# A change to a kernel

A Trainium2 kernel in Tile. Each change is traced through the code before it is run; then its result is given, and at the end why.

## The inputs

From the reference program:

~~~python
D_MODEL = 1024
BATCH = 1
SEQ = 256
DEPTH = 1
MLA_HEADS = 8
MLA_NOPE = 64
MLA_ROPE = 32
MLA_QK = MLA_NOPE + MLA_ROPE
MLA_V = 64
MLA_W = MLA_HEADS * MLA_V
MLA_Q_RANK = 256
MLA_KV_RANK = 128
ROPE_THETA = 10000.0
Q_BLOCK = 128
RWKV_HEADS = 8
RWKV_N = 64
RWKV_W = RWKV_HEADS * RWKV_N
DECAY_LORA = 64
AAA_LORA = 64
GATE_LORA = 128
MIX_W = MLA_W + RWKV_W
MLA_IN = MLA_Q_RANK + MLA_KV_RANK + MLA_ROPE
RWKV_IN = 3 * RWKV_W + DECAY_LORA + AAA_LORA + GATE_LORA
IN_W = MLA_IN + RWKV_IN
N_GROUPS = 4
EXPERTS_PER_GROUP = 8
N_EXPERTS = N_GROUPS * EXPERTS_PER_GROUP
TOP_K = 2
D_EXPERT = 256
NORM_EPS = 1e-6
LNX_EPS = 64e-5
DEPTH_2 = 2
D_PLE = 256
D_POOL = 512
D_CONV = D_MODEL - D_POOL
POOL_WINDOWS = (2, 4, 8, 16)
N_POOL_GROUPS = len(POOL_WINDOWS)
POOL_GROUP_DIM = D_POOL // N_POOL_GROUPS
CONV_WIDTH = 31
D_IN_PROJ = D_POOL + 2 * D_CONV
D_FF_DENSE = 2816
N_EXPERTS_2 = 8
D_FF_EXPERT = 3584
N_DENSE = (DEPTH_2 + 1) // 2
N_MOE = DEPTH_2 // 2
LN_EPS = 1e-5
def setup_inputs(seed=0):
    out = dict(first_inputs(seed))
    for name, value in second_inputs(seed + 1).items():
        if name != "x":
            out[name + "_2"] = value
    return out
def setup_inputs(seed=0):
    import zlib
    import numpy as np
    out = dict(_drawn_inputs(seed))
    spreads = {}
    factors = {'g_cq': 39.512,
     'rw_k_k': 44.671,
     'rw_k_a': 3.895,
     'rw_lnx_g': 7.944,
     'rw_lnx_b': 34.814,
     'b_group': 39.959,
     'b_expert': 22.173,
     'pool_scale_2': 5.848,
     'conv_b_2': 6.229,
     'conv_ln_g_2': 21.887,
     'conv_ln_b_2': 24.998,
     'g_kn': 16.512,
     'g_ckv': 3.293,
     'g_qn': 3.153,
     'g_mla_out': 6.902,
     'g_ffn': 4.526}
    for name, (base, spread) in spreads.items():
        noise = np.random.default_rng([zlib.crc32(name.encode()), seed]).standard_normal(out[name].shape)
        drawn = base * np.exp(spread * noise) if base else spread * noise
        out[name] = __import__('jax').numpy.asarray(drawn.astype(out[name].dtype))
    for name, factor in factors.items():
        out[name] = (out[name] * factor).astype(out[name].dtype)
    return out
~~~

## The kernel

This version passes the check below. Parts that the changes do not touch are left out, as marked.

~~~python
import math
from contextlib import ExitStack
import concourse.bass as bass
import concourse.tile as tile
from concourse import mybir
from concourse.masks import make_identity
F32 = mybir.dt.float32
F32R = mybir.dt.float32r
I32 = mybir.dt.int32
U32 = mybir.dt.uint32
AF = mybir.ActivationFunctionType
ALU = mybir.AluOpType
AX = mybir.AxisListType
PSUM = bass.MemoryType.PSUM
ADD, SUB, MUL = ALU.add, ALU.subtract, ALU.mult
MAX, MIN, EQ = ALU.max, ALU.min, ALU.is_equal
P = 128
D = 1024
KC = D // P
NT = 2
TOK = 256
NEG = -1.0e30
INV_FREQ = [10000.0 ** (-i / 16.0) for i in range(16)]
# ... lines 24 to 26 left out
TWO_PI_INV = 1.0 / (2.0 * math.pi)
class Kern:
    def __init__(self, nc, tc, ctx):
        self.nc, self.tc, self.ctx = nc, tc, ctx
        self.n = 0
        self.const = ctx.enter_context(tc.tile_pool(name="const", bufs=1))
    def nm(self, s):
        self.n += 1
        return f"{s}_{self.n}"
    def psum(self, ctx, bufs=8, name="ps"):
        return ctx.enter_context(self.tc.tile_pool(name=name, bufs=bufs, space=PSUM))
    def ps(self, pool=None):
        return (pool or self.ps_pool).tile([P, 512], F32, tag="ps", name=self.nm("ps"))
    def t(self, pool, shape, dt=F32, tag=None, bufs=None):
        n = self.nm(tag or "t")
        if tag is None:
            tag = n
        kw = {} if bufs is None else {"bufs": bufs}
        return pool.tile(list(shape), dt, tag=tag, name=n, **kw)
    def c(self, shape, dt=F32):
        return self.t(self.const, shape, dt)
    def base_consts(self):
        nc = self.nc
        self.one = self.c([P, 1])
        nc.vector.memset(self.one, 1.0)
        self.ident = self.c([P, P])
        make_identity(nc, self.ident)
        self.ones_r, self.upper_r = self.c([P, P], F32R), self.c([P, P], F32R)
        nc.vector.tensor_copy(self.ones_r, self.one.to_broadcast([P, P]))
        self.ones = self.ones_r.bitcast(F32)
        nc.gpsimd.affine_select(out=self.upper_r, in_=self.ones, pattern=[[1, P]], compare_op=ALU.is_gt,
                                fill=0.0, base=0, channel_multiplier=-1)
    def stream_pools(self, ctx, raw=6, split=3, side="left"):
        tc = self.tc
        self.raw = ctx.enter_context(tc.tile_pool(name="raw", bufs=raw, reuse_waits="tile", side=side))
        self.spl = ctx.enter_context(tc.tile_pool(name="spl", bufs=split, reuse_waits="tile", side=side))
    def load(self, src, kc, n, room=None, queue=None, parts=1):
        r = self.t(self.raw, [P, kc, n], F32, tag="raw") if room is None else room.rearrange("p (k n) -> p k n", k=kc)
        for i in range(parts):
            o = (slice(None), slice(i * kc // parts, (i + 1) * kc // parts))
            self.loaded = (queue or self.nc.sync).dma_start(r[o], src.rearrange("(k p) n -> p k n", p=P)[o]).ins
        return r
    def split(self, src, shape=None, hi=None, lo=None, parts=1, engine=None):
        nc = self.nc
        if hi is None:
            shape = shape or list(src.shape)
            hi = self.t(self.spl, shape, F32R, tag="whi")
            lo = self.t(self.spl, shape, F32R, tag="wlo")
        parts = min(parts, src.shape[1]) if len(src.shape) > 2 else 1
        n = src.shape[1] // parts
        for i in range(parts):
            o = (slice(None), slice(i * n, (i + 1) * n))
            self.last = [nc.scalar.activation(hi[o], src[o], AF.Copy).ins,
                         (engine or nc.vector).tensor_tensor(lo[o], src[o], hi[o], op=SUB).ins]
        return hi, lo
    def behind(self, after):
        ctx = ExitStack()
        for i in after or ():
            ctx.enter_context(self.tc.issue_after(i))
        return ctx
    def mm3(self, out, a, b, first, last):
        mm = self.nc.tensor.matmul
        mm(out, a[0], b[0], start=first, stop=False)
        mm(out, a[0], b[1], start=False, stop=False)
        return mm(out, a[1], b[0], start=False, stop=last).ins
    def warm(self, func, after=None):
        src = self.one if after is None else after
        o = self.c([P, 1])
        self.nc.scalar.activation(o, src, func, scale=0.0, bias=self.one)
# ... lines 96 to 118 left out
    def rstd(self, pool, ss, n, eps, shape=None):
        nc = self.nc
        v = self.t(pool, list(ss.shape), F32, **(dict(tag="rstd", bufs=4) if ss.shape[1] < P else dict(tag="rstdw", bufs=1)))
        nc.vector.tensor_scalar(v, ss, 1.0 / n, eps, op0=MUL, op1=ADD)
        nc.vector.reciprocal(v, v)
        self.root = nc.scalar.activation(v, v, AF.Sqrt).ins
        return v
    def transpose_rows(self, rows, hi, lo, col=None, bias=None, full=None):
        nc = self.nc
        for c in range(KC):
# ... lines 129 to 139 left out
def mixer1(K, a, x, late, beside):
    nc, tc = K.nc, K.tc
    with ExitStack() as ctx:
        def open_pool(name, bufs=1, side="left"):
            cx = ctx.enter_context(ExitStack())
            p_ = cx.enter_context(tc.tile_pool(name=name, bufs=bufs, reuse_waits="tile", side=side))
            return cx, p_
# ... lines 147 to 150 left out
        tmpA = ctxA.enter_context(tc.tile_pool(name="m1At", bufs=2, reuse_waits="tile"))
        K.stream_pools(ctxA, 4, 3)
        K.ps_pool = K.psum(ctxA)
        T = lambda shape, dt=F32: K.t(pool, shape, dt)
        L = lambda shape, dt=F32: K.t(poolL, shape, dt)
        A = lambda shape, dt=F32: K.t(poolA, shape, dt)
        W = lambda shape, tag, dt=F32, bufs=None: K.t(tmp, shape, dt, tag=tag, bufs=bufs)
        WB = lambda shape, tag, dt=F32, bufs=None: K.t(tmpB, shape, dt, tag=tag, bufs=bufs)
        WC = lambda shape, tag, dt=F32, bufs=None: K.t(tmpC, shape, dt, tag=tag, bufs=bufs)
        WA = lambda shape, tag, dt=F32, bufs=None: K.t(tmpA, shape, dt, tag=tag, bufs=bufs)
# ... lines 161 to 175 left out
        hT = (A([P, KC, TOK], F32R), A([P, KC, TOK], F32R))
        K.transpose_rows(xr, hT[0], hT[1], col=cols["g_mix"])
# ... lines 178 to 242 left out
        def feats(col0, width, each):
            for m in range(width // P):
                if m % 2 == 0:
                    w = K.split(early[0] if col0 == 1952 else w_in(col0 + m * P))
                ps = K.ps()
                for c in range(KC):
                    K.mm3(ps[:, :TOK], tuple(z[:, c, (m % 2) * P:(m % 2 + 1) * P] for z in w),
                          tuple(z[:, c, :] for z in hT), c == 0, c == KC - 1)
                each(m, ps[:, :TOK])
        def shifted(dst, ps, f):
            nc.scalar.activation(dst, ps, AF.Copy, scale=omu[:, f:f + 1])
            nc.vector.scalar_tensor_tensor(dst[:, 1:], ps[:, :TOK - 1], cols["mu"][:, f:f + 1], dst[:, 1:],
                                           op0=MUL, op1=ADD)
# ... lines 256 to 272 left out
        sg = A([P, NT, 512])
# ... lines 274 to 289 left out
        SC = -math.exp(-0.5)
# ... lines 291 to 309 left out
        X = L([P, 4, NT, 6, 64])
        BK = L([P, 4, NT, 4, 64])
# ... lines 312 to 314 left out
        def r_each(m, ps):
            shifted(rr[:, m, :], ps, m)
            nc.vector.tensor_tensor(sl(X, m, 0, 1), nat(rr[:, m, :]), nat(ei[:, m, :]), op=MUL)
# ... lines 318 to 320 left out
        def k_norm():
            if norms:
                m, sq = norms.pop()
                nc.tensor.matmul(kn[32 * m:32 * m + 32, :TOK], bo[:, 48:80], sq, start=True, stop=True)
        def k_each(m, ps):
            k_norm()
            shifted(kr[:, m, :], ps, 4 + m)
            nc.scalar.activation(kk[:, m, :], kr[:, m, :], AF.Copy, scale=cols["k_k"][:, m:m + 1])
            sq = WA([P, TOK], "sq")
            nc.scalar.activation(sq, kk[:, m, :], AF.Square)
            norms.append((m, sq))
            ka = WA([P, TOK], "ka")
            nc.vector.tensor_scalar(ka, ag[:, m, :], cols["k_a"][:, m:m + 1], oka[:, m:m + 1], op0=MUL, op1=ADD)
            nc.vector.tensor_tensor(kr[:, m, :], kr[:, m, :], ka, op=MUL)
            nc.vector.tensor_tensor(sl(BK, m, 1, 2), nat(kr[:, m, :]), nat(ev[:, m, :]), op=MUL)
        feats(928, 512, k_each)
        def v_each(m, ps):
            k_norm()
            f = 8 + m
            for t in range(NT):
                dst = X[:, m, t, 4:6, :].rearrange("p j s -> p (j s)")
                nc.scalar.activation(dst, ps[:, t * P:(t + 1) * P], AF.Copy, scale=omu[:, f:f + 1])
                lo_ = 1 - t
                nc.vector.scalar_tensor_tensor(dst[:, lo_:], ps[:, t * P + lo_ - 1:t * P + P - 1],
                                               cols["mu"][:, f:f + 1], dst[:, lo_:], op0=MUL, op1=ADD)
# ... lines 346 to 370 left out
        def bonus():
            for m in range(4):
                ps = K.ps()
                nc.tensor.matmul(ps[:, :TOK], bo, bon[:, m, :], start=True, stop=True)
                v = X[:, m, :, 4:6, :].rearrange("p t j s -> p t (j s)")
                nc.vector.tensor_tensor(bon[:, m, :].rearrange("p (t s) -> p t s", t=2),
                                        ps[:, :TOK].rearrange("p (t s) -> p t s", t=2), v, op=MUL)
        ctxA.close()
        K.ps_pool = K.psum(ctx, 4, "ps1")
        ps_mla = K.psum(ctx, 4, "ps2")
        ctxC, poolC = open_pool("m1C")
        tmpC = ctxC.enter_context(tc.tile_pool(name="m1Ct", bufs=2, reuse_waits="tile"))
# ... lines 383 to 421 left out
        SCALE = 96 ** -0.5
        out = K.t(poolC, [P, NT, 512])
        K.roots = []
# ... lines 425 to 515 left out
        tmpB = ctxB.enter_context(tc.tile_pool(name="m1Bt", bufs=2, reuse_waits="tile", side="right"))
        hf = lambda j: slice(64 * j, 64 * j + 64)
        HG, GR = [], []
# ... lines 519 to 537 left out
        def level(u, lev):
            o = WB([P, 4, P], "Hl", bufs=6)
            nc.gpsimd.tensor_tensor(o, HG[u[0]][:, 4 * u[1]:4 * u[1] + 4, :],
                                    lmask[:, lev, :].unsqueeze(1).to_broadcast([P, 4, P]), op=MUL)
            return o
        def each4(lhs, rhs, n=P):
            ps = K.ps()
            for h in range(4):
                nc.tensor.matmul(ps[:, h * n:(h + 1) * n], lhs[:, h, :], rhs(h), start=True, stop=True)
            return ps[:, :4 * n].rearrange("p (h s) -> p h s", h=4)
# ... lines 548 to 580 left out
        UV = [K.t(poolB, [P, 512]) for _ in range(4)]
        TPT = K.t(poolB, [P, 4, 4, 64])
        Uv = [K.t(poolB, [P, 8, 64]) for _ in range(NT)]
        for t in range(NT):
# ... lines 585 to 588 left out
            VV = WB([P, 512], "Hl", bufs=6)
# ... lines 590 to 608 left out
        S = None
        for c in range(4):
# ... lines 611 to 649 left out
            if c < 3:
                S = S2
# ... lines 652 to 657 left out
        late_pool = lambda name, bufs: late.enter_context(tc.tile_pool(name=name, bufs=bufs, reuse_waits="tile", side="right"))
        poolD, tmpD = late_pool("m1D", 1), late_pool("m1Dt", 2)
        K.stream_pools(late, 3, 2, "right")
        WD = lambda shape, tag, dt=F32, bufs=None: K.t(tmpD, shape, dt, tag=tag, bufs=bufs)
# ... lines 662 to 715 left out
def iota_row(K, pool, n, base=0, dt=F32):
    nc = K.nc
    it = K.t(pool, [P, n], I32, tag=f"ioti{n}", bufs=1)
    nc.gpsimd.iota(it, pattern=[[1, n]], base=base, channel_multiplier=0)
    o = K.t(pool, [P, n], F32, tag=f"iotf{n}", bufs=1)
    nc.gpsimd.tensor_copy(o, it)
    return o
def top2(K, pool, vals, iota, A):
    nc = K.nc
    n = vals.shape[-1]
    W = lambda shape, tag, dt=F32: K.t(pool, shape, dt, tag=tag, bufs=2)
    m8, i8, f8, o1 = W([P, 8], "m8"), W([P, 8], "i8", U32), W([P, 8], "f8"), W([P, n], "o1")
    nc.vector.max(m8, vals)
    nc.vector.max_index(i8, m8, vals)
    nc.vector.tensor_copy(f8, i8)
    nc.vector.tensor_scalar(o1, iota[:, :n], f8[:, 0:1], None, op0=EQ)
    return m8, f8, nc.vector.scalar_tensor_tensor(A, iota[:, :n], f8[:, 1:2], o1, op0=EQ, op1=ADD).ins
def top2_weights(K, pool, m8, f8, iota, comb, scale=None):
    nc = K.nc
    n = comb.shape[-1]
    W = lambda shape, tag, dt=F32: K.t(pool, shape, dt, tag=tag, bufs=2)
    d, w1, w2, c1 = W([P, 1], "d"), W([P, 1], "w1"), W([P, 1], "w2"), W([P, n], "c1")
# ... lines 738 to 746 left out
    nc.vector.tensor_tensor(comb, comb, c1, op=ADD)
def moe1_small(K, a, pool):
    nc = K.nc
    T = lambda shape: K.t(pool, shape)
    E = 32
# ... lines 752 to 760 left out
def moe1(K, a, x, wpool, small, beside=None, cap=32):
    nc, tc = K.nc, K.tc
    E, F = 32, 256
    with ExitStack() as ctx:
        def open_pool(name, bufs=1):
            return ctx.enter_context(tc.tile_pool(name=name, bufs=bufs, reuse_waits="tile", side="right"))
        pool, tmp, more = open_pool("e1"), open_pool("e1t", 2), open_pool("e1w", 2)
        T = lambda shape, dt=F32: K.t(pool, shape, dt)
        W = lambda shape, tag, dt=F32, bufs=None: K.t(tmp, shape, dt, tag=tag, bufs=bufs)
        wr, br, gp = small
        iota = iota_row(K, pool, 32)
        slots = iota
# ... lines 773 to 810 left out
        A, comb, slot, over = T([P, NT, E], F32R), T([P, NT, E]), T([P, NT, E]), T([P, NT, E])
# ... lines 812 to 840 left out
        def hots(e0):
            h = W([P, NT, 8, 32], "hot", F32R)
            for t in range(NT):
                eq = nc.vector.tensor_tensor(h[:, t], slots.unsqueeze(1).to_broadcast([P, 8, 32]),
                                             slot[:, t, e0:e0 + 8].unsqueeze(2).to_broadcast([P, 8, 32]), op=EQ).ins
            return h.rearrange("p t e s -> p t (e s)"), eq
# ... lines 847 to 904 left out
        acc = [K.ps() for _ in range(4)]
        xg, gu = None, []
        for g in range(8):
            o = (g % 2) * P
            if g % 2 == 0:
# ... lines 910 to 913 left out
                for k in range(KC):
# ... lines 915 to 923 left out
                    else:
                        nc.vector.tensor_scalar(xg[:, k, :], ps[:, :256], gp[:, k:k + 1], None, op0=MUL)
            for e in range(len(gu), min(4 * g + 4 + AHEAD[g], E)):
                w = K.t(more if e % 7 > 4 else wpool, [P, 2, KC, F], F32, tag="gu")
                parts = [w[:, 0], w[:, 1]]
                if e % 8 == 7 and e < 31:
                    parts[0] = K.t(more, [P, KC, F], F32, tag="half", bufs=1)
                for z, n in zip(parts, ("w_gate", "w_up")):
# ... lines 932 to 941 left out
            for k in range(KC):
                for e in range(4):
                    for z, i in wg[e]:
                        to = ps[32 * e:32 * e + 32, i:i + F] if len(wg[e]) > 1 else ps[32 * e:32 * e + 32, :]
                        nc.tensor.matmul(to, xg[:, k, o + 32 * e:o + 32 * e + 32], z[:, k] if len(wg[e]) > 1 else z[:, :, k, :],
                                         start=(k == 0 and i == 0), stop=(k == KC - 1 and i == wg[e][-1][1]))
            sg = W([P, F], "sg", bufs=1)
            nc.scalar.activation(sg, ps[:, :F], AF.Silu)
            hid = W([P, F], "hid", bufs=1)
            nc.vector.tensor_tensor(hid.rearrange("q (k p) -> q p k", k=2), sg.rearrange("q (p k) -> q p k", k=2),
                                    ps[:, F:].rearrange("q (p k) -> q p k", k=2), op=MUL)
            pt = K.ps()
            for k in range(2):
                nc.tensor.transpose(pt[:, k * P:(k + 1) * P], hid[:, k * P:(k + 1) * P], K.ident)
            hT = W([P, 2, P], "hT", bufs=1)
            nc.scalar.activation(hT, pt[:, :256].rearrange("p (k s) -> p k s", k=2), AF.Copy)
            pt = K.ps()
            for t in range(NT):
# ... lines 960 to 966 left out
            for e in range(4):
                r = slice(32 * e, 32 * e + 32)
                nc.vector.tensor_copy(cw[r], ps[r, e:e + 1])
            for h in range(2):
                dh = (W([P, 512], "dhi", F32R, 1), W([P, 512], "dlo", F32R, 1))
                ps = K.ps()
                hs = slice(h * 512, (h + 1) * 512)
                for k in range(2):
                    for e in range(4):
                        nc.tensor.matmul(ps[32 * e:32 * e + 32, :], hT[:, k, 32 * e:32 * e + 32], wd[e][:, k, hs],
                                         start=(k == 0), stop=(k == 1))
                nc.scalar.activation(dh[0], ps, AF.Copy, scale=cw)
                nc.vector.scalar_tensor_tensor(dh[1], ps, cw, dh[0], op0=MUL, op1=SUB)
                for t in range(NT):
                    for z in dh:
                        nc.tensor.matmul(acc[2 * t + h], hotT[:, t * P:(t + 1) * P], z,
                                         start=(g == 0 and z is dh[0]), stop=(g == 7 and z is dh[1]))
        for t in range(NT):
            for h in range(2):
                o = x[:, t, h * 512:(h + 1) * 512]
                nc.vector.tensor_tensor(o, acc[2 * t + h], o, op=ADD)
AHEAD = (0, 2, 2, 2, 2, 2, 3, 0)
ALPHA = 4.0 ** 0.25
PARTS = 4
CV = 1
NV = 3
V4B = 2
WHO = "avapavapavapavap"
ORD = (0, 1, 2, 3)
RAW = 8
class Block2:
    def __init__(self, K, a, x):
        self.K, self.a, self.x = K, a, x
    def room(self, pool, xg_bufs):
        self.pool, self.xg_bufs = pool, xg_bufs
        self.pw = self.T([P, NT, D])
    def phase(self, name, f, *args):
        with self.K.tc.tile_pool(name=name, bufs=2, reuse_waits="tile") as self.tmp:
            f(*args)
    def T(self, shape, dt=F32):
        return self.K.t(self.pool, shape, dt)
    def W(self, shape, tag, dt=F32, bufs=None):
        return self.K.t(self.tmp, shape, dt, tag=tag, bufs=bufs)
    def pair(self, shape=(P, KC, TOK)):
        return tuple(self.K.t(self.pool, list(shape), F32R, tag=tag) for tag in ("xTh", "xTl"))
    def params(self, pool, brief, tmp):
        K, a = self.K, self.a
        row = lambda ap: ap.rearrange("l (n p) -> (l n) p", p=P)
        self.cols = K.columns(pool, [
            ("scale", row(a["pool_scale_2"])), ("cb", row(a["conv_b_2"])), ("lg", row(a["conv_ln_g_2"])),
            ("lb", row(a["conv_ln_b_2"]))] + [
            (f"w{l}", a["conv_w_2"][l, :, 0:P]) for l in range(2)], tmp)
        self.cw = K.columns(brief, [(f"w{l}", a["conv_w_2"][l].rearrange("j (c p) -> (j c) p", p=P)) for l in range(2)], tmp)
        self.taps = [K.t(pool, [P, NV, 8, 4]) for l in range(2)]
        self.id32 = K.t(pool, [P, 32])
    def fill_taps(self):
        K, nc = self.K, self.K.nc
        for l in range(2):
# ... lines 1025 to 1027 left out
            for g in range(4):
                i = slice(32 * g, 32 * g + 32)
                ps = K.ps()
                for r in range(4):
# ... lines 1032 to 1038 left out
        for r in range(4):
            i = slice(32 * r, 32 * r + 32)
            nc.vector.tensor_copy(self.id32[i, :], K.ident[i, i])
    def pads(self):
        K, nc = self.K, self.K.nc
        self.rc = self.W([P, 4, TOK], "rc", bufs=1)
        cnt = iota_row(K, self.tmp, 16, base=1)
        for g in range(4):
            nc.gpsimd.memset(self.rc[:, g, 16:], 1.0 / (2 << g))
            nc.gpsimd.tensor_scalar(self.rc[:, g, :16], cnt, float(2 << g), None, op0=MIN)
        nc.vector.reciprocal(self.rc[:, :, :16], self.rc[:, :, :16])
        self.upad = self.W([P, 4 * (TOK + 16)], "upad", bufs=1).rearrange("p (m t) -> p m t", m=4)
        nc.gpsimd.memset(self.upad[:, :, 0:16], 0.0)
    def rows_T(self, hl, tiles=range(NT)):
        K, nc = self.K, self.K.nc
        for t in tiles:
            for q in range(2):
                ps = K.ps()
                for c in range(4):
                    cc = 4 * q + c
                    nc.tensor.transpose(ps[:, c * P:(c + 1) * P], self.x[:, t, cc * P:(cc + 1) * P], K.ident)
                o = lambda z: z[:, 4 * q:4 * q + 4, t * P:(t + 1) * P]
                K.split(ps.rearrange("p (c t) -> p c t", c=4), hi=o(hl[0]), lo=o(hl[1]))
    def feat(self, hl, wh, m, ps):
        K = self.K
        k0 = 0
        total = sum(w[0].shape[1] for w in wh)
        for w in wh:
            for c in range(w[0].shape[1]):
                K.mm3(ps, tuple(z[:, c, m * P:(m + 1) * P] for z in w), tuple(z[:, k0 + c, :] for z in hl),
                      k0 + c == 0, k0 + c == total - 1)
            k0 += w[0].shape[1]
    def quarter(self, src, q, h):
        return self.K.split(self.K.load(src[q * 512:(q + 1) * 512, h * 512:(h + 1) * 512], 4, 512), parts=PARTS)
    def rows_out(self, hl, src, acc, halves=(0, 1), ahead={}, hook=None, at=0, cols=(0, 1)):
        K = self.K
        after, ws = None, {}
        for q in halves:
            for n, (t, h) in enumerate(((0, 0), (0, 1), (1, 0), (1, 1)) if q or at else ((0, 0), (1, 0), (0, 1), (1, 1))):
# ... lines 1078 to 1089 left out
                if hook and n == at:
                    hook()
                    hook, after = None, K.last
    def norm(self, acc, gname, bname, l, tags=("lng", "lnb"), sizes=(D, D), bufs=1, after=None, gb=None):
        K, nc, a, x = self.K, self.K.nc, self.a, self.x
        gb = gb or [self.W([P, n], tag, bufs=bufs)[:, :D] for tag, n in zip(tags, sizes)]
# ... lines 1096 to 1115 left out
        K, nc, a, x = self.K, self.K.nc, self.a, self.x
# ... lines 1117 to 1151 left out
        def diagonals(m):
            dg = self.W([P, 32, 32], "dg", bufs=2)
            nc.vector.tensor_tensor(dg, self.id32.unsqueeze(1).to_broadcast([P, 32, 32]),
                                    self.taps[l][:, m - CV].rearrange("p q g -> p (q g)").unsqueeze(2).to_broadcast([P, 32, 32]),
                                    op=MUL)
            return dg.rearrange("p (q g) c -> p q g c", q=8)
# ... lines 1158 to 1212 left out
        acc = [[K.ps() for _ in range(2)] for _ in range(NT)]
# ... lines 1214 to 1246 left out
    def ple_part(self, l):
        K = self.K
        w = K.load(self.a["ple_w_2"][l], 2, D)
        if l:
            self.ple_w = K.split(w, parts=PARTS, engine=K.nc.gpsimd)
            return
        hi = [self.W([P, 32, 32], "dg", F32R, 2).rearrange("p q c -> p (q c)") for _ in range(2)]
        lo = [self.W([P, 4 * (TOK + 28)], "v4", F32R, V4B)[:, :D] for _ in range(2)]
        for c in range(2):
            K.split(w[:, c, :], hi=hi[c], lo=lo[c])
        self.ple_w = (hi, lo)
    def ple_rows(self, l):
        K, nc, a = self.K, self.K.nc, self.a
# ... lines 1260 to 1270 left out
    def ple_products(self, t, pT):
        K, nc = self.K, self.K.nc
        of = lambda z, c, i: z[c][:, i] if isinstance(z, list) else z[:, c, i]
        for h in range(2):
            i = slice(h * 512, (h + 1) * 512)
            ps = K.ps()
            for c in range(2):
                K.mm3(ps, tuple(z[:, c, :] for z in pT), tuple(of(z, c, i) for z in self.ple_w), c == 0, c == 1)
            nc.scalar.activation(self.pw[:, t, i], ps, AF.Copy)
    def ple(self, l, out=None):
        K, nc, a, x = self.K, self.K.nc, self.a, self.x
# ... lines 1282 to 1292 left out
        for t, c0, n in ((0, 0, 512), (0, 512, 512), (1, 0, 512)) + (((1, 512, 256), (1, 768, 256)) if l else ((1, 512, 512),)):
# ... lines 1294 to 1301 left out
        K, nc, a = self.K, self.K.nc, self.a
        xT, after = self.xT, self.after
        acc = [[K.ps() for _ in range(2)] for _ in range(NT)]
# ... lines 1305 to 1334 left out
    def moe(self, cap=P):
        K, nc, tc, a, x = self.K, self.K.nc, self.K.tc, self.a, self.x
        E, NS, HALF = 8, 2, P // 2
        MS, R = 1792, 7
        BANKS = ((0, 512), (512, 512), (1024, 512), (1536, 256))
# ... lines 1340 to 1344 left out
        def down_of(e, s, j):
            o = s * MS + j // 4 * (MS // 2)
            rows = a["exp_w2_2"][0, e, o:o + MS // 2, :].rearrange("(p r) d -> p (r d)", r=R)
            return rows[:, j % 4 * MS:(j % 4 + 1) * MS]
# ... lines 1349 to 1361 left out
        nc.gpsimd.tensor_tensor(xs[1][:, 0, :], x[:, 0, :], xs[0][:, 0, :], op=SUB)
        lT = self.W([P, 512], "sg", bufs=1)[:E, :TOK]
        nc.vector.tensor_copy(lT, ps[:E, :TOK])
        lg = K.ps()
# ... lines 1366 to 1369 left out
        A, comb, slot = self.T([P, NT, E], F32R), self.T([P, NT, E]), self.T([P, NT, E])
# ... lines 1371 to 1374 left out
        ps = K.ps()
        nc.tensor.matmul(ps[:, :2 * E], K.upper_r, A.rearrange("p t e -> p (t e)"), start=True, stop=False)
        nc.tensor.matmul(ps[:, E:2 * E], K.ones_r, A[:, 0, :], start=False, stop=True)
        for t in range(NT):
            nc.tensor.matmul(ps[:, 2 * E:3 * E], K.ones_r, A[:, t, :], start=(t == 0), stop=(t == 1))
# ... lines 1380 to 1383 left out
        slots = K.t(self.pool, [P, P], F32, tag=f"ioti{P}", bufs=1)
        nc.gpsimd.tensor_copy(slots.rearrange("p (s i) -> p i s", i=2), iota.rearrange("p (i s) -> p i s", i=2))
        twice = iota[:, :HALF].unsqueeze(1).to_broadcast([P, 2, HALF])
        def gather(e):
            h = self.W([P, NT, P], "hot", F32R)
# ... lines 1389 to 1391 left out
            def fill():
                for k in range(0, KC, 2):
                    ps = K.ps()
                    for i in range(2):
                        for q in range(2):
                            o = (2 * i + q) * P
                            for t in range(NT):
                                nc.tensor.matmul(ps[:, o:o + P], xs[i][:, t, (k + q) * P:(k + q + 1) * P], h[:, t, :],
                                                 start=(t == 0), stop=(t == NT - 1))
                    nc.scalar.activation(g[:, k:k + 2, 0], ps[:, :TOK].rearrange("p (q s) -> p q s", s=P), AF.Copy)
                    nc.vector.tensor_copy(g[:, k:k + 2, 1], ps[:, TOK:].rearrange("p (q s) -> p q s", s=P))
                return g, h
            return fill
        mm = nc.tensor.matmul
        def arms(e, f):
            with tc.If(many[e] > HALF) as c:
                f(False)
            with c.Else():
                f(True)
        def piece(few, rows, w, i, to, first, last, cut):
            if few:
                few_rows = rows.rearrange("p i s -> p (i s)")[:, 0::2]
                n = i.stop - i.start
                for o in range(0, n, 256 if cut else n):
                    m = 256 if cut else n
                    for q in range(2):
                        mm(to[:, o:o + m], few_rows, w[q][:, i.start + o:i.start + o + m], start=first and o == 0 and q == 0, stop=last and o + m == n and q == 1)
            else:
                for q, (a_, b_) in enumerate(((0, 0), (0, 1), (1, 0))):
                    mm(to, rows[:, a_], w[b_][:, i], start=first and q == 0, stop=last and q == 2)
        def up(few, e, g, to, k, w):
            for b, (o, n) in enumerate(BANKS):
                piece(few, g[:, k], w, slice(o, o + n), to[b][:, :n], k == 0, k == KC - 1, b < 2)
        def down(few, s, hT, acc, j, w):
            c0, c, cuts = j % 4 * MS, j % 4 * MS, 0
            while c < c0 + MS:
                c1 = min((c // 512 + 1) * 512, c0 + MS)
                r, h = divmod(c // 512, 2)
                i, to = slice(c - c0, c1 - c0), acc[h][:, c % 512:c % 512 + c1 - c]
                if j < 4:
                    cut = c1 - c == 512 and cuts < 2
                    cuts += cut
                    piece(few, hT[0][:, r], w, i, to, s == 0 and r == 0, s == NS - 1 and r == R - 1, cut)
                else:
                    o = slice(h * HALF, h * HALF + HALF) if few else slice(0, P)
                    mm(to[o], hT[1][:, R + r, ::2 if few else 1], w[0][:, i], start=False, stop=False)
                c = c1
        def turn(few, rows, pt, c0):
            for c in range(c0, min(c0 + 4, 2 * R)):
                z = rows[:, c // R * (MS // 2) + c % R:(c // R + 1) * (MS // 2):R]
                if few:
                    mm(pt[:, (c - c0) * P:(c - c0 + 1) * P], z, both, start=True, stop=True)
                else:
                    nc.tensor.transpose(pt[:, (c - c0) * P:(c - c0 + 1) * P], z, K.ident)
        def transposed(e, h):
            ps = K.ps()
            two = self.W([P, 512], "sg", bufs=1)[:, :TOK].rearrange("p (t q) -> p t q", t=NT)
            for t in range(NT):
                nc.vector.tensor_scalar(two[:, t, :].rearrange("p (i s) -> p i s", i=2), twice, slot[:, t, e:e + 1], None, op0=EQ)
            arms(e, lambda few: [nc.tensor.transpose(ps[:, t * P:(t + 1) * P], two[:, t, :] if few else
                                                     h[:, t, :].bitcast(F32), K.ident) for t in range(NT)])
            hotT = self.W([P, NT, P], "hotT", F32R, 1)
            nc.vector.tensor_copy(hotT, ps[:, :TOK].rearrange("p (t q) -> p t q", t=2))
            return hotT
        def back(d, hotT, t, ps):
            for i in range(2):
                mm(ps, hotT[:, t, :], d[i], start=(i == 0), stop=(i == 1))
            return ps
        def add(e, ps, t, h):
            o = x[:, t, h * 512:(h + 1) * 512]
            nc.vector.scalar_tensor_tensor(o, ps, comb[:, t, e:e + 1], o, op0=MUL, op1=ADD)
        def ended(acc, h, bufs=1):
            return K.split(acc[h], hi=self.W([P, 512], "dh", F32R, 1), lo=self.W([P, 512], "dl", F32R, 1))
        def finish(e, acc, hotT):
            for h in range(2):
                d = ended(acc, h)
                yield
                ps = [back(d, hotT, t, K.ps()) for t in range(NT)]
                for t in range(NT):
                    add(e, ps[t], t, h)
            yield
        def finish_last(e, acc, hotT):
            z = self.W([P, MS], "gs", F32R, 1)
            ds = [ended(acc, 0), K.split(acc[1], hi=z[:, :512], lo=z[:, 512:1024])]
            K.warm(AF.Sqrt, ds[1][0][:, 0:1].bitcast(F32))
            ps = [[back(ds[h], hotT, t, K.ps()) for h in range(2)] for t in range(NT)]
            self.xT = self.pair()
            gb = self.W([P, KC * TOK], "xg0", F32, 1)
            for t in self.norm(None, "ln2_g_2", "ln2_b_2", 1, after=[K.loaded], gb=[gb[:, :D], gb[:, D:2 * D]]):
                if t == 1:
                    self.rows_T(self.xT, (0,))
                if t < NT:
                    with K.behind(K.applied if t else None):
                        for h in range(2):
                            add(e, ps[t][h], t, h)
        def past():
            ps = K.ps()
            n = nc.values_load(mosti[0:1, 0:1], min_val=0, max_val=TOK)
            with tc.If(n > cap):
                b0, b1, b2 = (self.W([P, n], tag, F32, 1) for tag, n in (("xg1", KC * TOK), ("hd", MS), ("hT", MS)))
                g = b0[:, :1024].rearrange("p (k s) -> p k s", k=KC)
                h2 = b0[:, 1024:1280].rearrange("p (t s) -> p t s", t=NT)
                hotT = b0[:, 1280:1536].rearrange("p (t s) -> p t s", t=NT)
                sg = b0[:, 1536:]
                w = b1[:, :1024]
                hd, hT = b1[:, 1024:1536], b2[:, :512]
                sl, cb, ci = self.W([P, NT, E], "fsl", bufs=1), self.W([P, NT, E], "fcb", bufs=1), self.W([P, E], "fci", F32, 1)
                def rows(src, q):
                    nc.gpsimd.dma_start(w.rearrange("p (k n) -> p k n", k=2), src[q * 256:(q + 1) * 256, :].rearrange("(k p) n -> p k n", p=P))
                def half(src):
                    for q in range(4):
                        rows(src, q)
                        for c in range(2):
                            nc.tensor.matmul(ps, g[:, 2 * q + c, :], w[:, c * 512:(c + 1) * 512], start=(q + c == 0), stop=(q + c == 4))
                for r0 in range(cap, TOK, P):
                    nc.vector.tensor_scalar(sl, slot, -float(r0), None, op0=ADD)
                    nc.vector.tensor_copy(cb, comb)
                    nc.vector.tensor_copy(ci, cnt)
                    with tc.For_i(0, E, 1) as e:
# ... lines 1511 to 1513 left out
                        with tc.If(ne_ > r0):
# ... lines 1515 to 1528 left out
                            for s in range(7):
                                i = slice(s * 512, (s + 1) * 512)
                                half(pick("exp_w1_2")[:, i])
                                nc.scalar.activation(sg, ps, AF.Silu)
                                half(pick("exp_w3_2")[:, i])
                                nc.vector.tensor_tensor(hd, sg, ps, op=MUL)
                                for c in range(4):
                                    nc.tensor.transpose(ps[:, c * P:(c + 1) * P], hd[:, c * P:(c + 1) * P], K.ident)
                                nc.vector.tensor_copy(hT, ps)
                                for h in range(2):
                                    for q in range(2):
                                        rows(pick("exp_w2_2")[i, h * 512:(h + 1) * 512], q)
                                        for c in range(2):
                                            cc = 2 * q + c
                                            nc.tensor.matmul(ps, hT[:, cc * P:(cc + 1) * P], w[:, c * 512:(c + 1) * 512],
                                                             start=(cc == 0), stop=(cc == 3))
                                    nc.scalar.activation(sg, ps, AF.Copy)
                                    for t in range(NT):
                                        nc.tensor.matmul(ps, hotT[:, t, :], sg, start=True, stop=True)
                                        o = x[:, t, h * 512:(h + 1) * 512]
                                        nc.vector.scalar_tensor_tensor(o, ps, cb[:, t, 0:1], o, op0=MUL, op1=ADD)
                        for z, shp in ((sl, [P, NT, E]), (cb, [P, NT, E])):
                            s2 = self.W(shp, "fsh", bufs=2)
                            nc.vector.tensor_copy(s2, z)
                            nc.vector.tensor_copy(z[:, :, 0:E - 1], s2[:, :, 1:E])
                        s3 = self.W([P, E], "fs3", bufs=1)
                        nc.vector.tensor_copy(s3, ci)
                        nc.vector.tensor_copy(ci[:, 0:E - 1], s3[:, 1:E])
        fill = gather(0)
        nc.vector.tensor_copy(cnti, cnt)
        def take(n, e, s, k, **how):
            w = K.load(down_of(e, s, k) if n == "down" else up_of(n, e, s, k), 1, MS)
            if n == "down" and k > 3:
                return k, [w[:, 0]]
            b = lambda z: z.rearrange("p k (b q) -> p (k b) q", b=4)
            hl = K.split(b(w), **how)
            return k, [z.rearrange("p b q -> p (b q)") for z in hl]
        jobs = []
        for i in range(E * NS + 1):
            e, s = divmod(i, NS)
            if i < E * NS:
                jobs += [(n, e, s, (q, q + 1)) for n in ("exp_w1_2", "exp_w3_2") for q in range(0, KC, 2)]
            if i:
                jobs += [("down", *divmod(i - 1, NS), ((q, q + 4), (q + 4, q))[(i - 1) % NS]) for q in range(4)]
        taken = {}
        def ahead(n):
            if n < len(jobs) and n not in taken:
                name, e, s, ks = jobs[n]
                taken[n] = [take(name, e, s, k) for k in ks]
        for n in range(2):
            name, e, s, ks = jobs[n]
            taken[n] = []
            for i, k in enumerate(ks):
                with K.behind(rows + self.hot if n or i else None):
                    taken[n].append(take(name, e, s, k, parts=PARTS, engine=None if (n, i) == (1, 0) else nc.gpsimd))
        gs = {0: fill()}
        for t in range(NT):
            with K.behind(K.last):
                top2_weights(K, self.tmp, *tops[t][:2], iota, comb[:, t, :])
                nc.gpsimd.tensor_scalar(x[:, t, :], x[:, t, :], ALPHA, None, op0=MUL)
        most, mosti = self.T([P, 1]), self.T([P, 1], I32)
        nc.vector.tensor_reduce(most, cnt, axis=AX.X, op=MAX)
        nc.vector.tensor_copy(mosti, most)
        many = [nc.values_load(cnti[0:1, e:e + 1], engines=[mybir.EngineType.PE], min_val=0, max_val=TOK,
                               skip_runtime_bounds_check_because="counts of the rows, 0 to 256, made above") for e in range(E)]
        ups, hT, accs, ends = {}, {}, {}, iter(())
        def turned(i, c, pts):
            n = min(4, 2 * R - c) * P
            if c == 0:
                hT[i] = (self.W([P, R, 2, P], "hT", F32R, 1), self.W([P, 2 * R, P], "hd", F32, 1))
            hl, hd = hT[i][0], hT[i][1].rearrange("p c s -> p (c s)")
            o = slice(c * P, c * P + n)
            sg = self.W([P, 512], "sg", bufs=1)
            nc.scalar.activation(sg[:, :n], pts[0][:, :n], AF.Silu)
            nc.vector.tensor_tensor(hd[:, o], sg[:, :n], pts[1][:, :n], op=MUL)
            m = min(n, R * P - c * P)
            if m > 0:
                o = slice(c, c + m // P)
                K.split(hT[i][1][:, o], hi=hl[:, o, 0], lo=hl[:, o, 1])
        def evict(banks, tag):
            z = self.W([P, MS], tag, F32, 1)
            for b, (o, n) in enumerate(BANKS):
                nc.scalar.activation(z[:, o:o + n], banks[b][:, :n], AF.Copy)
            return z
        for n, (name, e, s, ks) in enumerate(jobs):
            ahead(n + 1)
            i = NS * e + s
            tiles = taken.pop(n)
            q = min(ks)
            if name == "down":
                if s == 0 and q == 0:
                    accs[e] = [K.ps() for _ in range(2)]
                if i == E * NS - 1 and q == 0:
                    for c in range(0, 2 * R, 4):
                        pts = [K.ps() for _ in range(2)]
                        arms(e, lambda few: [turn(few, rows, pt, c) for rows, pt in zip(ups[i], pts)])
                        turned(i, c, pts)
                arms(e, lambda few: [down(few, s, hT[i], accs[e], *t) for t in tiles])
                if s == NS - 1 and q == 1:
                    hotT = transposed(e, gs[e][1])
                if s == NS - 1 and q == 3:
                    if e == E - 1:
                        finish_last(e, accs.pop(e), hotT)
                    else:
                        ends = finish(e, accs.pop(e), hotT)
                        next(ends)
                continue
            first = name == "exp_w1_2"
            if (e, s, q, first) == (E - 2, 1, 0, True):
                past()
            if q == 0:
                banks = [K.ps() for _ in range(4)]
            g = gs[e][0]
            before = first and i > 0
            if before:
                pts = [K.ps() for _ in range(2)]
                turns = lambda few: [turn(few, rows, pt, 2 * q) for rows, pt in zip(ups[i - 1], pts)]
                if s == 0:
                    arms(e - 1, turns)
            def f(few):
                if before and s:
                    turns(few)
                for t in tiles:
                    up(few, e, g, banks, *t)
            arms(e, f)
            if before:
                turned(i - 1, 2 * q, pts)
            if q == 6:
                z = evict(banks, "gs" if first else "us")
                ups.setdefault(i, []).append(z)
                if not first and s == NS - 1 and e + 1 < E:
                    gs[e + 1] = gather(e + 1)()
            if first and q in (2, 6):
                next(ends, None)
def whole(tc, a, out):
    nc = tc.nc
    with ExitStack() as ctx:
        K = Kern(nc, tc, ctx)
# ... lines 1667 to 1670 left out
        B = Block2(K, a, x)
        b2c = ctx.enter_context(tc.tile_pool(name="b2c", bufs=1))
        c0 = ctx.enter_context(ExitStack())
        m1c = c0.enter_context(tc.tile_pool(name="m1c", bufs=1))
        with ExitStack() as late:
            small = []
            def beside(tmp):
                B.params(b2c, m1c, tmp)
                small.extend(moe1_small(K, a, m1c))
            w_out = mixer1(K, a, x, late, beside)
            c1 = ctx.enter_context(ExitStack())
            K.ps_pool, K.ps_f = K.psum(c1, 6), K.psum(c1, 2, "psf")
            wpool = c1.enter_context(tc.tile_pool(name="wp", bufs=5, reuse_waits="tile"))
            K.t(wpool, [P, 2, D], F32, tag="dn0", bufs=2)
            w_out()
        moe1(K, a, x, wpool, small, B.fill_taps)
        c1.close()
        c0.close()
        K.ps_pool = K.psum(ctx, name="ps4")
        with ExitStack() as c2:
            pool = c2.enter_context(tc.tile_pool(name="b2", bufs=1, reuse_waits="tile"))
# ... lines 1692 to 1698 left out
            with ExitStack() as c3:
                K.stream_pools(c3, RAW, 4)
                B.phase("moe", B.moe)
            with ExitStack() as c3:
                K.stream_pools(c3, 6, 4)
                B.phase("ple1", B.ple, 1, out)
_INS = ['x', 'positions', 'g_mix', 'w_in', 'g_cq', 'w_uq', 'g_ckv', 'w_uk', 'w_uv', 'g_qn', 'g_kn', 'g_mla_out',
# ... lines 1706 to 1710 left out
_OUT = ((1, 256, 1024), 'float32')
def kernel(**inputs):
# ... lines 1713 to 1717 left out
    for name in _INS:
        a = _np.ascontiguousarray(inputs[name])
        arrays[f"in_{name}_dram"] = a
        args[name] = nc.dram_tensor(f"in_{name}_dram", a.shape, mybir.dt.from_np(a.dtype), kind="ExternalInput").ap()
    dt = mybir.dt.from_np(_np.dtype(_OUT[1]))
    out = nc.dram_tensor("out_0_dram", _OUT[0], dt, kind="ExternalOutput").ap()
# ... lines 1724 to 1728 left out
~~~

## The check

Each version is built for the chip and then run in the instruction-level simulator with its race detector on. The run must end, and the outputs must be finite and agree with the reference within bounds. A version can fail by a data race, a semaphore race, a deadlock, NaN or inf, wrong values, a read of memory that it has not written, or a refusal by the build. The simulator fills memory that was never written with NaN and refuses most reads of bytes that still belong to an earlier tile. Tile gives a tile its slot at its first write; tiles of one tag take their slots in the order in which the code first writes them, while other ready work may be reordered; a deadlock over slots is found when the kernel is built.

## Change 1, to the kernel above

~~~diff
--- before.py
+++ after.py
@@ -993,7 +993,7 @@
 V4B = 2
 WHO = "avapavapavapavap"
 ORD = (0, 1, 2, 3)
-RAW = 8
+RAW = 9
 class Block2:
     def __init__(self, K, a, x):
         self.K, self.a, self.x = K, a, x
@@ -1422,19 +1422,16 @@
         def up(few, e, g, to, k, w):
             for b, (o, n) in enumerate(BANKS):
                 piece(few, g[:, k], w, slice(o, o + n), to[b][:, :n], k == 0, k == KC - 1, b < 2)
-        def down(few, s, hT, acc, j, w):
-            c0, c, cuts = j % 4 * MS, j % 4 * MS, 0
+        def down(few, s, hd, acc, j, w):
+            c0 = c = j % 4 * MS
             while c < c0 + MS:
                 c1 = min((c // 512 + 1) * 512, c0 + MS)
                 r, h = divmod(c // 512, 2)
-                i, to = slice(c - c0, c1 - c0), acc[h][:, c % 512:c % 512 + c1 - c]
-                if j < 4:
-                    cut = c1 - c == 512 and cuts < 2
-                    cuts += cut
-                    piece(few, hT[0][:, r], w, i, to, s == 0 and r == 0, s == NS - 1 and r == R - 1, cut)
-                else:
-                    o = slice(h * HALF, h * HALF + HALF) if few else slice(0, P)
-                    mm(to[o], hT[1][:, R + r, ::2 if few else 1], w[0][:, i], start=False, stop=False)
+                o = slice((r + h) % 2 * HALF, (r + h) % 2 * HALF + HALF) if few else slice(0, P)
+                n = 2 if few else 1
+                mm(acc[h][o, c % 512:c % 512 + c1 - c], hd[:, j // 4 * R + r, ::n], w[0][:, c - c0:c1 - c0],
+                   start=s == 0 and j < 4 and r < n and c % 512 == 0,
+                   stop=s == NS - 1 and j > 3 and r >= R - n and c1 % 512 == 0)
                 c = c1
         def turn(few, rows, pt, c0):
             for c in range(c0, min(c0 + 4, 2 * R)):
@@ -1488,13 +1485,13 @@
             ps = K.ps()
             n = nc.values_load(mosti[0:1, 0:1], min_val=0, max_val=TOK)
             with tc.If(n > cap):
-                b0, b1, b2 = (self.W([P, n], tag, F32, 1) for tag, n in (("xg1", KC * TOK), ("hd", MS), ("hT", MS)))
+                b0, b1 = (self.W([P, n], tag, F32, 1) for tag, n in (("xg1", KC * TOK), ("hd", MS)))
                 g = b0[:, :1024].rearrange("p (k s) -> p k s", k=KC)
                 h2 = b0[:, 1024:1280].rearrange("p (t s) -> p t s", t=NT)
                 hotT = b0[:, 1280:1536].rearrange("p (t s) -> p t s", t=NT)
                 sg = b0[:, 1536:]
                 w = b1[:, :1024]
-                hd, hT = b1[:, 1024:1536], b2[:, :512]
+                hd, hT = b1[:, 1024:1536], self.W([P, 512], "dh", F32, 1)
                 sl, cb, ci = self.W([P, NT, E], "fsl", bufs=1), self.W([P, NT, E], "fcb", bufs=1), self.W([P, E], "fci", F32, 1)
                 def rows(src, q):
                     nc.gpsimd.dma_start(w.rearrange("p (k n) -> p k n", k=2), src[q * 256:(q + 1) * 256, :].rearrange("(k p) n -> p k n", p=P))
@@ -1558,7 +1555,7 @@
         nc.vector.tensor_copy(cnti, cnt)
         def take(n, e, s, k, **how):
             w = K.load(down_of(e, s, k) if n == "down" else up_of(n, e, s, k), 1, MS)
-            if n == "down" and k > 3:
+            if n == "down":
                 return k, [w[:, 0]]
             b = lambda z: z.rearrange("p k (b q) -> p (k b) q", b=4)
             hl = K.split(b(w), **how)
@@ -1569,7 +1566,7 @@
             if i < E * NS:
                 jobs += [(n, e, s, (q, q + 1)) for n in ("exp_w1_2", "exp_w3_2") for q in range(0, KC, 2)]
             if i:
-                jobs += [("down", *divmod(i - 1, NS), ((q, q + 4), (q + 4, q))[(i - 1) % NS]) for q in range(4)]
+                jobs += [("down", *divmod(i - 1, NS), (q, q + 1)) for q in range(0, 8, 2)]
         taken = {}
         def ahead(n):
             if n < len(jobs) and n not in taken:
@@ -1595,16 +1592,10 @@
         def turned(i, c, pts):
             n = min(4, 2 * R - c) * P
             if c == 0:
-                hT[i] = (self.W([P, R, 2, P], "hT", F32R, 1), self.W([P, 2 * R, P], "hd", F32, 1))
-            hl, hd = hT[i][0], hT[i][1].rearrange("p c s -> p (c s)")
-            o = slice(c * P, c * P + n)
+                hT[i] = self.W([P, 2 * R, P], "hd", F32, 1)
             sg = self.W([P, 512], "sg", bufs=1)
             nc.scalar.activation(sg[:, :n], pts[0][:, :n], AF.Silu)
-            nc.vector.tensor_tensor(hd[:, o], sg[:, :n], pts[1][:, :n], op=MUL)
-            m = min(n, R * P - c * P)
-            if m > 0:
-                o = slice(c, c + m // P)
-                K.split(hT[i][1][:, o], hi=hl[:, o, 0], lo=hl[:, o, 1])
+            nc.vector.tensor_tensor(hT[i].rearrange("p c s -> p (c s)")[:, c * P:c * P + n], sg[:, :n], pts[1][:, :n], op=MUL)
         def evict(banks, tag):
             z = self.W([P, MS], tag, F32, 1)
             for b, (o, n) in enumerate(BANKS):
@@ -1624,9 +1615,9 @@
                         arms(e, lambda few: [turn(few, rows, pt, c) for rows, pt in zip(ups[i], pts)])
                         turned(i, c, pts)
                 arms(e, lambda few: [down(few, s, hT[i], accs[e], *t) for t in tiles])
-                if s == NS - 1 and q == 1:
+                if s == NS - 1 and q == 4:
                     hotT = transposed(e, gs[e][1])
-                if s == NS - 1 and q == 3:
+                if s == NS - 1 and q == 6:
                     if e == E - 1:
                         finish_last(e, accs.pop(e), hotT)
                     else:
~~~

### Trace

1. The hunks in order.
   - `RAW` goes from 8 to 9, so tag `raw` has one more slot in the moe phase.
   - `down` becomes one fp32 matmul per column run, from `hd` into the halves of `acc[h]`, with new `start`/`stop`.
   - In `past`, the scratch `hT` moves from a `[P, MS]` tile of tag `hT` to `self.W([P, 512], "dh", F32, 1)`.
   - `take` returns every `down` load unsplit.
   - The down jobs become pairs `(q, q + 1)` for q = 0, 2, 4, 6.
   - `turned` drops the `hT` tile and its split; `hT[i]` is now the `hd` tile.
   - `transposed` is called at q == 4 and the finishing code at q == 6.

2. Space. A raw slot is `[P, 1, 1792]` F32, 7168 bytes per partition. The removed tag `hT` held `[P, 7, 2, 128]`, also 1792 words or 7168 bytes, with one buffer. Tag `dh` already holds `[P, 512]` at 2048 bytes and the new tile has the same size. The printed sum is +7168 − 7168 = 0.

3. Do the column runs of `down` cover everything? For j = 0, c is 0, 512, 1024, then 1536 to 1792. For j = 1 it is 1792 to 2048, then 2048, 2560, 3072. For j = 2, the runs start at 3584 and end with 5120 to 5376. For j = 3 they start with 5376 to 5632 and end at 7168. Each run stays inside one 512-column bank. The row chunk is `j // 4 * R + r`; `turn` fills chunk c from features `c // R * 896 + c % R` with step 7, and `down_of` puts row 7p + r in partition p at column block r. These agree.

4. Are the `start` flags right? With many rows n = 1, so r = 0 starts both banks in whole 512-column runs at j = 0, s = 0. With few rows n = 2: r = 0 writes half h, r = 1 writes half 1 − h, and each starts its own half.
   - The run r = 1, h = 1 starts on columns 0 to 255 at c = 1536; columns 256 to 511 follow at c = 1792 with no start.
   - The PSUM page of the Trainium skill says that a first matmul clears the bits of the whole 2 KiB bank over the quadrants it writes, and that a later one overwrites where the bit is clear. So the second run overwrites correctly, and a start on one 64-partition half leaves the other half's quadrants alone.

5. Are the `stop` flags and halves complete? For few rows, r = 5 and r = 6 close at j = 7 with `c1 % 512 == 0`; r = 5, h = 0 closes on 5376 to 5632. Every partition of both banks is written, and `transposed` builds `two` with the slot match repeated in both halves, so the product with `hotT` adds the halves. The operands are fp32 on both sides, M is 64 or 128, and the output starts at partition 0 or 64. The access is legal and the sum is the intended one.

6. Job indices. `min(ks)` for a down job is now 0, 2, 4 or 6. `accs[e]` is made at s == 0, q == 0, `hotT` at q == 4, and it is used at q == 6. All of these values occur, in that order. No leftover user of the old pair `hT[i][0]`, `hT[i][1]` remains in the printed lines.

7. Who else holds tag `dh`? `ended` takes `hi=self.W([P, 512], "dh", F32R, 1)`, one slot. `finish` runs `d = ended(acc, h)`, then `yield`, and only on the next call runs `back(d, hotT, t, K.ps())`. So between two calls a live `dh` tile waits for its readers. Is `past` called in such a gap?
   - The list for i = 12 is the up jobs of (6, 0), then the down jobs of (5, 1). The last of those, q == 6, executes `ends = finish(5, ...)` and `next(ends)`: tile A of `dh` is written from `accs[5][0]` and the generator stops at its first `yield`.
   - The next job is `exp_w1_2` of e = 6, s = 1, q = 0. The test `(e, s, q, first) == (E - 2, 1, 0, True)` with E = 8 is met, and `past()` is traced.
   - `past` writes tile B of `dh` by `nc.vector.tensor_copy(hT, ps)` inside `tc.If(n > cap)`.
   - The readers of A come at `if first and q in (2, 6): next(ends, None)`, at q = 2, after `past`.
   So B's first write is traced between A's write and A's reads, with one slot.

8. Could A's readers be scheduled ahead of the conditional block, freeing the slot? They are PE matmuls that need `hotT`, A, its low part, and a fresh PSUM tile each from `K.ps()`. That PSUM tile has tag `ps`. The tiles of that tag are first written in code order: the `ps` of `past`, then `banks` of (6, 1), then `pts`, then the two of `back`.
   - `ps = K.ps()` in `past` sits before the `If`, but no printed line outside the `If` writes it; `values_load` reads `mosti`. Its first write is thus inside the block.
   - The block is one scheduling unit, so its `ps` write cannot go out alone while its write of B waits.
   Therefore `back` waits for the block, the block waits for the `dh` slot, and that slot waits for the release of A, which waits for `back`. The cycle closes.

9. Does the runtime value of `n` matter? The block and its slot requests are traced whether or not `n > 128` holds, so the cycle exists on any inputs. The former tag `hT` had no such gap: its previous tile was last read by the down jobs of (5, 1), all traced before `past`, and the next was first written in `turned` after `past`. The same holds for `hd` in this version: the reads of (5, 1) precede `past`, and `turned(12, 0, ...)` follows it.

10. Remaining places. The raw loads of down tiles are now read directly by PE in job order, two per job, prefetched one job ahead, within nine slots. The pair of whi/wlo tiles is now used by the up jobs only. Neither adds a wait on later code. Lines 1511 to 1513 and 1515 to 1528 are left out; they lie inside the same block and cannot release A.

11. Weighing. The flags, halves, indices and space all close. The fault left is the single `dh` slot held by `finish(5)` while `past` asks for it, with the only release behind `past` in PSUM slot order. It holds on every schedule and is met when slots are allocated. The forecast is a deadlock over slots found by the build.

Verdict before the run: it deadlocks (chance of passing: 6 in 100).

### Result

The version deadlocked.

~~~text
DeadlockException: Deadlock detected!
Tile dh_2484_17346 (needed by I-17343, BassTileConditionalBlock from kernel.py::1487) is waiting for a slot of tag 'dh' of pool 'moe' (bufs=1); all of that tag's slots are held by dh_2473_17312.
Tile whi_2501_17884 (needed by I-17886, InstActivation from kernel.py::79) is waiting for a slot of tag 'whi' of pool 'spl' (bufs=4); all of that tag's slots are held by whi_2468_17285, whi_2471_17291, whi_2476_17318, whi_2479_17324.
Tile raw_2547_18216 (needed by I-18217, InstDMACopy from kernel.py::67) is waiting for a slot of tag 'raw' of pool 'raw' (bufs=9); all of that tag's slots are held by raw_2500_17882, raw_2503_17888, raw_2513_17976, raw_2516_17982, raw_2522_18058, raw_2525_18064, raw_2534_18145, raw_2537_18151, raw_2544_18210.
If the tiles on a line above must be live at the same time, raise bufs= for their tag or give some of them another tag.
  line 1715, in kernel: with tile.TileContext(nc) as tc:
~~~

## Trying a fix

Steps 7 and 8 found it: dh_2484_17346, needed by conditional block I-17343, is `past`'s `hT`; dh_2473_17312 is held by `finish(5)`. The `whi` and `raw` lines follow. Tag `sg`, same size, is idle there: `transposed(5)` read it before `past`; `turned(12, 0)` writes it after.

~~~diff
--- before.py
+++ after.py
@@ -1492,5 +1492,5 @@
                 sg = b0[:, 1536:]
                 w = b1[:, :1024]
-                hd, hT = b1[:, 1024:1536], self.W([P, 512], "dh", F32, 1)
+                hd, hT = b1[:, 1024:1536], self.W([P, 512], "sg", bufs=1)
                 sl, cb, ci = self.W([P, NT, E], "fsl", bufs=1), self.W([P, NT, E], "fcb", bufs=1), self.W([P, E], "fci", F32, 1)
                 def rows(src, q):
~~~

The block then waits only for the transposes that read `two`, all traced before `past`, so no wait leads back to `finish(5)`. Each `sg` tile holds 512 F32 words, so the space total stays the same and `RAW = 9` remains. The risks are a left-out line inside the block using tag `sg`, or a fault in the new `down` flags that the deadlock hid. Both look small: steps 3 to 6 hold. Chance of passing: 87 in 100.

The patched version passed the check.

The run confirms that the new `hT` closes no slot cycle and that the rest of change 1 passes the check; the patched version was not run on a chip. It cures the fault for the check and keeps all of change 1 except the tag of that one scratch tile. The forecast's "waits only for the transposes that read `two`" holds for tag `sg` alone: the block also asks for `xg1` and `hd`. The run does not show whether `n > cap` held.

## Why change 1 failed

The rule, from the message, is that a conditional block whose tile needs a slot of a tag whose slots are all held cannot be placed until one of the tiles in them is released. When the tag has one slot and the release comes only from readers that must follow the block, no order exists. Step 8's link through tag `ps` is likely; the message names no `ps` tile. Before change 1, `finish` paused in the same place, but `past` took its scratch from tag `"hT"`.

On a chip. The build stops while the instructions are being ordered, so no program exists and nothing reaches a chip.

The trace in hindsight. Step 7 decided it: it found the `dh` tile alive across `yield`, and job (6, 1, 0) calling `past` before q = 2. The message confirms both tiles and the conditional block.

Step 8 puts `banks` before `pts`, but with s = 1 `f` calls `turns` before `up`, so the `pts` of q = 0 are first written before `banks`. Both still come after the `ps` of `past` and before the tiles of `back`, so the step's argument does not change. The patched version settles the space, indices and flags of steps 2 to 6 for the inputs that the check ran; it does not show which arms those inputs took. Step 10 rests partly on left-out lines inside the block.

To carry over. When scratch moves to another tag, count the tiles of that tag that are live where the scratch is first written, including one held by a generator paused at `yield` whose reads are traced only later. If they fill the tag's slots, ask whether the last reads of one of them can come before the scratch is written.
